# A change to a kernel

A Trainium2 kernel in Tile. Each change is traced through the code before it is run; then its result is given, and at the end why.

## The inputs

From the reference program:

~~~python
D_MODEL = 2048
BATCH = 1
SEQ = 256
DEPTH = 2
N_A = DEPTH // 2
N_B = DEPTH - N_A
N_HEADS = 16
HEAD_DIM = D_MODEL // N_HEADS
CONV_WIDTH = 3
D_FF = 4 * D_MODEL
BLOCK_Q = 128
NORM_EPS = 1e-6
kernel_name = "yoco_shortconv_stickbreaking_sandwich"
_drawn_inputs = setup_inputs
def setup_inputs(seed: int = 0) -> dict:
    key = jax.random.key(seed)
    ks = jax.random.split(key, 16)
    D = D_MODEL
    f32 = jnp.float32
    def nrm(k, shape, fan_in):
        return jax.random.normal(k, shape, f32) * (fan_in ** -0.5)
    def gain(k, shape):
        return 1.0 + 0.02 * jax.random.normal(k, shape, f32)
    return {
        "x": jax.random.normal(ks[0], (BATCH, SEQ, D), f32),
        "a_w_in": nrm(ks[1], (N_A, D, 3 * D), D),
        "a_conv_w": nrm(ks[2], (N_A, CONV_WIDTH, D), CONV_WIDTH),
        "a_w_out": nrm(ks[3], (N_A, D, D), D),
        "kv_norm_g": gain(ks[4], (D,)),
        "w_kv": nrm(ks[5], (D, 2 * D), D),
        "b_w_q": nrm(ks[6], (N_B, D, D), D),
        "b_w_o": nrm(ks[7], (N_B, D, D), D),
        "mix_pre_g": gain(ks[8], (DEPTH, D)),
        "mix_post_g": gain(ks[9], (DEPTH, D)),
        "mlp_pre_g": gain(ks[10], (DEPTH, D)),
        "mlp_post_g": gain(ks[11], (DEPTH, D)),
        "mlp_w_up": nrm(ks[12], (DEPTH, D, D_FF), D),
        "mlp_w_down": nrm(ks[13], (DEPTH, D_FF, D), D_FF),
    }
def setup_inputs(seed=0):
    import zlib
    import numpy as np
    out = dict(_drawn_inputs(seed))
    spreads = {}
    factors = {'kv_norm_g': 17.354, 'mix_post_g': 2.961, 'mlp_pre_g': 3.238, 'mlp_post_g': 3.686}
    for name, (base, spread) in spreads.items():
        noise = np.random.default_rng([zlib.crc32(name.encode()), seed]).standard_normal(out[name].shape)
        drawn = base * np.exp(spread * noise) if base else spread * noise
        out[name] = __import__('jax').numpy.asarray(drawn.astype(out[name].dtype))
    for name, factor in factors.items():
        out[name] = (out[name] * factor).astype(out[name].dtype)
    return out
~~~

## The kernel

This version passes the check below. Parts that the changes do not touch are left out, as marked.

~~~python
import numpy as np
import concourse.bass as bass
import concourse.tile as tile
from concourse import mybir
from concourse._compat import with_exitstack
F32 = mybir.dt.float32
F32R = mybir.dt.float32r
AF = mybir.ActivationFunctionType
ALU = mybir.AluOpType
P = 128
D = 2048
T = 256
NB = T // P
# ... lines 14 to 17 left out
LEAD = 6
CH = 8
CW = CH * P
HALF = CW // 2
EDGE = 4
# ... lines 23 to 31 stand in the diff
G_MIX0, G_KV, G_MIX1, G_C0, G_C1, G_C2, G_MLP0, G_MLP1 = range(8)
NG = 8
B_POST0, B_MPOST0, B_POST1, B_MPOST1 = range(4)
# ... lines 35 to 41 stand in the diff
        return View(self, [(a, b)], lambda t: t[:, a:b])
    def view(self, spans, ap):
        return View(self, spans, ap)
class View:
    def __init__(self, buf, spans, ap):
        self.buf, self.spans, self.ap = buf, spans, ap
    def w(self):
        return self.ap(self.buf.tile)
    def r(self):
        t = self.ap(self.buf.tile)
        return t.bitcast(F32) if self.buf.dt == F32R else t
    def as3(self, pattern, **sizes):
        return View(self.buf, self.spans, lambda t: self.ap(t).rearrange(pattern, **sizes))
    def bc(self, n):
        return View(self.buf, self.spans, lambda t: self.ap(t).unsqueeze(1).to_broadcast([P, n, self.spans[0][1] - self.spans[0][0]]))
    def on(self, f):
        return View(self.buf, self.spans, lambda t: f(self.ap(t)))
# ... lines 59 to 65 stand in the diff
    def __init__(self, slots):
        self.slots = slots
        self.tasks = []
        self.clock = 0.0
        self.banks = [None] * 8
        self.fifo = {c: [] for c in slots}
# ... lines 72 to 77 stand in the diff
        t.start = t.end = None
        for v in reads:
            b = v.buf
# ... lines 81 to 83 left out
            if not b.home:
                b.reads += [(p, q, t) for p, q in v.spans]
            b.users.append(t)
        for b in own:
# ... lines 88 to 93 stand in the diff
                for p, q in v.spans:
                    for a, z, w in b.writes + b.reads:
                        if a < q and p < z:
                            t.preds.add(w)
            for p, q in v.spans:
                b.writes = [e for e in b.writes if not (p <= e[0] and e[1] <= q)]
                b.reads = [e for e in b.reads if not (p <= e[0] and e[1] <= q)]
# ... lines 101 to 111 stand in the diff
        return t
    def _own(self, b, t):
        b.owner = t
        t.allocs.append(b)
        if b.bank is not None:
# ... lines 117 to 122 stand in the diff
    def place(self):
        tasks, sem = self.tasks, self.SEM
        for t in reversed(tasks):
            d = t.ideal if t.eng == "PE" and not t.side else (t.due if t.due is not None else t.ideal + 25.0)
# ... lines 127 to 133 stand in the diff
        for t in tasks:
            for b in t.allocs:
                live[b] = len(set(b.users))
        turn = {c: 0 for c in self.slots}
        ready = {e: [] for e in ("PE", "DVE", "ACT", "SP", "POOL")}
# ... lines 139 to 149 left out
        table = None
        def slot_time(t):
# ... lines 152 to 158 left out
            at = 0.0
            for c, n in need.items():
                if len(free[c]) < n:
# ... lines 162 to 167 stand in the diff
                if e == "PE":
                    cands = [t for t in lst if t.side]
                    if nxt < len(main) and main[nxt].left == 0:
# ... lines 171 to 221 left out
            for x in t.succs:
                x.left -= 1
                lat = sem if x.eng != e or t.kb else 0.0
                if x.eng == "PE" and x.side:
# ... lines 226 to 239 stand in the diff
                if not live[b] and b.bank is None and b.cls is not None:
                    free[b.cls].append((last_use[b] + sem, b.slot))
# ... lines 242 to 255 left out
def seven(stage, i, q, j):
    if stage == "up":
        return UP_SEVEN if (q, j) != (0, 0) else ()
# ... lines 259 to 266 stand in the diff
    nc = tc.nc
    ctx.enter_context(tc.manual_schedule(engines=None))
    const = ctx.enter_context(tc.tile_pool(name="const", bufs=1))
    pages = ctx.enter_context(tc.tile_pool(name="pages", bufs=1))
    psum = ctx.enter_context(tc.tile_pool(name="ps", bufs=1, space=bass.MemoryType.PSUM))
    plan = Plan(SLOTS)
    def home(shape, dt, name):
        b = Buf(None, shape, dt, name)
        b.home = True
        b.tile = const.tile(shape, dt, name=name)
        return b
    def page(cls, shape, dt, name):
        return Buf(cls, shape, dt, name)
    def bank(i, name):
        return Buf("ps", [P, 512], F32, name, bank=i)
# ... lines 282 to 284 left out
    ones = home([P, P], F32, "ones")
    later = home([P, P], F32, "later")
    causal = home([P, P], F32, "causal")
# ... lines 288 to 293 stand in the diff
    used = [0]
    def g(i, k):
        return gv.view([(i * KD + k, i * KD + k + 1)], lambda t: t[:, i, k : k + 1])
# ... lines 297 to 300 left out
    def sub(v, a, b):
        lo = v.spans[0][0]
        return v.buf.col(lo + a, lo + b)
# ... lines 304 to 311 left out
    def act(out_, in_, func, scale=1.0, bias=0.0, accum=None, **kw):
# ... lines 313 to 322 left out
    def tt(out_, a, b, op, **kw):
        return plan.task(
            "DVE", dve(width(out_)), lambda: nc.vector.tensor_tensor(out_.w(), a.r(), b.r(), op=op),
            [a, b], [out_], **kw
        )
    def stt(out_, a, s, b, op0, op1, **kw):
        return plan.task(
            "DVE", dve(width(out_)) + 0.06,
            lambda: nc.vector.scalar_tensor_tensor(out_.w(), a.r(), val(s), b.r(), op0=op0, op1=op1),
            vs(a, s, b), [out_], **kw
        )
    def ts(out_, a, s0, s1, op0, op1=None, **kw):
        def fn():
            more = {"op1": op1} if op1 is not None else {}
            nc.vector.tensor_scalar(out_.w(), a.r(), val(s0), val(s1), op0=op0, **more)
        return plan.task("DVE", dve(width(out_), False), fn, vs(a, s0, s1), [out_], **kw)
# ... lines 339 to 342 left out
    def load(out_, src, **kw):
        return plan.task("SP", 0.06, lambda: nc.sync.dma_start(out_.w(), src), [], [out_], kb=width(out_) * 0.5, **kw)
    def load_add(out_, src, **kw):
        return plan.task(
            "POOL", 1.2, lambda: nc.gpsimd.dma_start(out_.w(), src, accum_op=ALU.add), [out_], [out_],
            kb=width(out_), **kw
        )
    def store(dst, v, **kw):
        return plan.task("SP", 0.06, lambda: nc.sync.dma_start(dst, v.r()), [v], [], kb=width(v) * 0.5, **kw)
    def mm(out_, lhsT, rhs, dur, start=True, stop=True, side=False, skip=False, **kw):
        return plan.task(
            "PE", dur,
# ... lines 355 to 368 stand in the diff
    once("DVE", 0.1, lambda: nc.vector.memset(eps.tile[:], EPS), [eps.col()])
    once("DVE", 0.2, lambda: nc.vector.memset(mean.tile[:], 1.0 / D), [mean.col()])
# ... lines 371 to 382 left out
    def lower(lo, raw, hi, gain=None):
# ... lines 384 to 387 left out
    def raw_page(name):
        return page("raw", [P, CW], F32, name)
    def split(raw, name, a=0, b=CW, parts=1, gains=None):
        hi, lo = page("hi", [P, CW], F32R, "h" + name), page("lo", [P, CW], F32R, "l" + name)
        n = (b - a) // parts
        for j in range(parts):
            c = (a + j * n, a + (j + 1) * n)
            gain = gains[j] if gains else None
            act(hi.col(*c), raw.col(*c), AF.Copy, scale=1.0 if gain is None else gain)
            lower(lo.col(*c), raw.col(*c), hi.col(*c), gain)
        return hi, lo
    def chunk(w, c, name, parts=1, gains=None):
        raw = raw_page("r" + name)
# ... lines 401 to 403 left out
        return split(raw, name, parts=parts, gains=gains)
# ... lines 405 to 408 left out
    def blk(X, k, i, b):
        o = at4(k % 4, i, b)
        return X[k // 4].view([(o, o + P)], lambda t: t[:, k % 4, i, b, :])
    def both(X, k, i):
        o = at4(k % 4, i)
        return X[k // 4].view([(o, o + NB * P)], lambda t: t[:, k % 4, i, :, :])
# ... lines 415 to 454 stand in the diff
                nc.tensor.matmul(
                    ps.w(), a.w(), w.w(), start=first and j == 0, stop=last and j == 2, skip_group_check=skip
                )
        plan.task("PE", PROD, fn, [xh, xl, hi, lo] + ([] if first else [ps]), [ps])
    class Group:
        def __init__(self, name, w, base, n, X, banks, evict, ks=1, gains=None, XS=None, sevens=(), seeds=None, qbanks=None, start=None):
# ... lines 461 to 464 left out
        def acc(self, b, c):
            if (b, c) not in self.ps:
                self.ps[b, c] = bank(self.banks[b][c], f"acc{b}{c}")
                if self.seeds is not None:
                    act(self.ps[b, c].col(), self.seeds[b][c], AF.Copy)
                    self.begun.add((b, c))
            return self.ps[b, c]
# ... lines 472 to 481 left out
        def half(self, b, c, i, last):
            hi, lo = self.parts(i)
            ps = self.acc(b, c)
            for k in range(self.ks):
                a = (k if self.ks == 2 else c) * HALF
                kk = i * self.ks + k
                product(
                    ps.col(), blk(self.X, kk, 0, b), blk(self.X, kk, 1, b), hi.col(a, a + HALF), lo.col(a, a + HALF),
                    self.first((b, c)), last and k == self.ks - 1, self.seeds is not None or bool(self.sevens),
                )
        def unit(self, b, i, last=False):
            for c in range(len(self.banks[b])):
# ... lines 494 to 517 stand in the diff
            def s(f):
                return form(self.XS, j, 0, f), form(self.XS, j, 1, f)
            def q(i):
                if i not in self.qs:
                    self.qs[i] = bank(self.qbanks[i], f"q{i}")
                return self.qs[i].col()
            def prod(ps, key, xs, part, half):
                hi, lo = part
                c = slice(half * HALF, (half + 1) * HALF)
# ... lines 527 to 541 stand in the diff
            lastseven = [j for j in order if j in self.sevens][-1]
            for b in range(NB):
# ... lines 544 to 570 left out
        def finish(self, b, c):
            self.evict(b, c, self.ps.pop((b, c)).col())
# ... lines 573 to 602 left out
    def run(groups, enter=False, leave=False):
# ... lines 604 to 612 left out
        for gr, i in units[first:last]:
            if i == 0 and gr.start is not None:
                gr.start()
            for b in range(NB):
                gr.unit(b, i, i == gr.n - 1)
            if i == gr.n - 1:
                for b, c in gr.order_out():
# ... lines 620 to 630 stand in the diff
        def __init__(self, name, post, src, dst, gain=None, tbanks=(0, 1), sevens=(), last=False, then=None):
            self.name, self.src, self.dst, self.gain, self.tbanks, self.sevens, self.last = name, src, dst, gain, tbanks, sevens, last
            self.post_row, self.turn, self.then = post, 0, then
            self.ss = [small(4) for _ in range(NB)]
            self.bias = [small() for _ in range(NB)]
            self.r = [small() for _ in range(NB)]
# ... lines 637 to 654 stand in the diff
            if scale is None:
                tt(mg.col(), ps, gp, ALU.mult, soon=1.0)
# ... lines 657 to 665 left out
        def finish(self, b):
# ... lines 667 to 669 left out
            for c in range(4):
                h = self.cols(self.h[b], c)
                stt(h, self.mg[b][c].col(), r, h, ALU.mult, ALU.add, soon=2.0 + c)
                if self.last:
                    store(rows512(self.dst, b, c), h, soon=3.0 + c)
# ... lines 675 to 712 stand in the diff
            r = self.hs[b]
            if self.gain is None:
                act(r, sub(s, 0, 1), AF.Sqrt, bias=eps.col(), scale=1.0 / D)
# ... lines 716 to 719 left out
    def convolution():
        rot = {"i": -1}
# ... lines 722 to 738 stand in the diff
        w = ws["in"]
        def load_x(q):
# ... lines 741 to 765 left out
        def enter(k):
            xp, gain = xpair[k // 2].col(k % 2 * T, (k % 2 + 1) * T).as3("p (b t) -> p b t", b=NB), g(G_MIX0, k)
# ... lines 768 to 778 left out
        def statistics():
            tt(acc.col(0, T), acc.col(0, T), acc.col(T, 2 * T), ALU.add)
            ps = bank(LEAD - 1, "ms")
            mm(ps.col(0, T), mean.col(), acc.col(0, T), 0.44)
            act(rstd, ps.col(0, T), AF.Sqrt, bias=eps.col())
            recip(rstd)
# ... lines 785 to 791 stand in the diff
            v = vring()
            tt(sub(v, 2, T + 2), sx, rstd2, ALU.mult)
            c = convs()
# ... lines 795 to 801 left out
            src = sb.as3("p (b t) -> p b t", b=NB)
# ... lines 803 to 806 left out
        pss = [next_bank("lead") for _ in range(LEAD)]
# ... lines 808 to 818 left out
        for i in range(LEAD // 3, KD):
            new = []
# ... lines 821 to 832 left out
    y = convolution()
    SETS = ([[0, 1], [2, 3]], [[4, 5], [6, 7]])
# ... lines 835 to 841 stand in the diff
        return SETS[s], qset(1 - s)
# ... lines 843 to 849 stand in the diff
                    n = 2 * j + c
                    if add is None:
                        st = page("c2", [P, 512], F32, "relu")
                        act(st.col(), ps, AF.Relu, soon=1.5)
                        st = st.col()
                    else:
# ... lines 856 to 862 stand in the diff
                    else:
                        act(r.col(), tr.col(), AF.Relu, soon=4.0)
# ... lines 865 to 867 left out
                    src = r.col().as3("p (k t) -> p k t", k=4)
                    act(piece(hid, n, 0, b), src, AF.Copy, soon=9.0)
                    tt(piece(hid, n, 1, b), src, piece(hid, n, 0, b), ALU.subtract, soon=10.0)
                    raws[b] = r
# ... lines 872 to 878 stand in the diff
                gr = Group(
                    f"u{i}{q}{j}", ws[f"up{i}{q}"], j * KD, KD, before.X, banks, up_evict(j, banks),
                    XS=before.XS, sevens=seven("up", i, q, j), qbanks=qb,
                )
                run([gr], enter=(q, j) == (0, 0))
            def down_evict(j):
                def evict(b, c, ps, add=None, op=None):
# ... lines 886 to 890 left out
                    to = part[j][b][c].col()
# ... lines 892 to 898 left out
            for j in range(2):
                banks, qb = next_set()
                seeds = None if q == 0 else [[part[j][b][c].col() for c in range(2)] for b in range(NB)]
                gr = Group(
                    f"d{i}{q}{j}", ws[f"dn{i}{q}"], j * KD, KD, hid, banks, down_evict(j),
                    XS=hidS, sevens=seven("dn", i, q, j), seeds=seeds, qbanks=qb,
# ... lines 905 to 911 stand in the diff
    def sublayer(norms, j):
        return lambda b, c, ps: norms.post(b, 2 * j + c, ps)
    mix0 = Norms("mix0", B_POST0, x, hs, gain=G_MLP0, sevens=UP_SEVEN)
    kv = Norms("kv", B_MPOST0, hs, hs)
    mix1 = Norms("mix1", B_POST1, hs, hs, gain=G_MLP1, sevens=UP_SEVEN)
    end = Norms("end", B_MPOST1, hs, out, last=True)
    def two_groups(name, w, X, norms):
        grs = []
# ... lines 920 to 926 stand in the diff
    run(outs, leave=True)
    mlp(0, mix0, kv)
    W3 = T + P
# ... lines 930 to 933 left out
    def abank(name):
        kind = "z" if name == "z" else "other"
        rot[kind] += 1
        return bank((4 if kind == "z" else 6) + rot[kind] % 2, name)
    A = {}
    chain = [None]
    def tabled(t):
        if chain[0] is not None and chain[0] not in t.preds:
            t.preds.add(chain[0])
            chain[0].succs.append(t)
        chain[0] = t
# ... lines 945 to 967 stand in the diff
            [(lo, lo + P), (lo + 2 * P, lo + 3 * P)],
            lambda t: t[:, lo : lo + W3].rearrange("p (a b) -> p a b", b=P)[:, 0:3:2, :],
        )
    cc = causal.view([(0, P)], lambda t: t[:].unsqueeze(1).to_broadcast([P, 2, P]))
    def scores(hd):
        z = bank(4 + hd % 2, "z")
        def fn():
            nc.tensor.matmul(z.tile[:, :T], kview(hd, 0, P).w(), qview(hd, 0, T).w(), start=True, stop=True)
# ... lines 976 to 999 stand in the diff
        def fn():
            nc.tensor.matmul(ex.tile[:], later_r.tile[:], first.w(), start=True, stop=False)
            nc.tensor.matmul(
                ex.tile[:].rearrange("p (a t) -> p a t", a=2)[:, :, P:], ones_r.tile[:],
                second.w().rearrange("p (a t) -> p a t", a=2), start=False, stop=True,
            )
# ... lines 1006 to 1018 stand in the diff
            nc.tensor.matmul(ot.tile[:, P:T], vv[1].w(), sub(a, T, W3).w(), start=False, stop=True)
        plan.task("PE", 0.68, fn, [a] + vv, [ot.col(0, T)], side=True)
# ... lines 1021 to 1041 stand in the diff
                then()
        return evict
    def slots(j):
# ... lines 1045 to 1047 left out
        for p in (a, b):
# ... lines 1049 to 1054 left out
            if p and p - 1 < NH // 4:
                for hd in pair(p - 1):
                    mixed(hd)
# ... lines 1058 to 1063 stand in the diff
    def values(j):
        banks = [[0, 1], [2, 3]] if j else [[4, 5], [6, 7]]
        return Group(f"v{j}", ws[f"v{j}"], 0, KD, kv.X, banks, lambda b, c, ps: keep_v(b, 2 * j + c, ps), gains=k_gains(G_KV, 1))
    groups = [values(0)]
    for j in range(4):
        for i, (kind, scale) in enumerate((("k", lambda b: kv.hs[b]), ("q", lambda b: rq[b]))):
            n = 2 * j + i
            banks = [[(2 * n + b) % 4] for b in range(NB)]
# ... lines 1072 to 1076 left out
    groups[1].start = to_attention
    groups.append(values(1))
# ... lines 1079 to 1088 stand in the diff
    mlp(1, mix1, end)
    plan.settle()
    plan.place()
    table = [None]
# ... lines 1093 to 1110 left out
    ks, ns = zip(*order)
# ... lines 1112 to 1115 left out
def banded(w, cols=CW, sevens=None):
# ... lines 1117 to 1120 left out
    for gi, pairs in enumerate(sevens or ()):
# ... lines 1122 to 1127 left out
def kernel(**inputs):
# ... lines 1129 to 1141 left out
    rows = [a["mix_post_g"][0], a["mlp_post_g"][0], a["mix_post_g"][1], a["mlp_post_g"][1]]
# ... lines 1143 to 1160 left out
    ap = {
        k: nc.dram_tensor(k, v.shape, _mybir.dt.from_np(v.dtype), kind="ExternalInput").ap()
        for k, v in arrays.items()
    }
    hs = nc.dram_tensor("hs", (T, D), _mybir.dt.float32, kind="Internal").ap()
# ... lines 1166 to 1172 left out
~~~

## The check

Each version is built for the chip and then run in the instruction-level simulator with its race detector on. The run must end, and the outputs must be finite and agree with the reference within bounds. A version can fail by a data race, a semaphore race, a deadlock, NaN or inf, wrong values, a read of memory that it has not written, or a refusal by the build. The simulator fills memory that was never written with NaN and refuses most reads of bytes that still belong to an earlier tile. Tile gives a tile its slot at its first write; tiles of one tag take their slots in the order in which the code first writes them, while other ready work may be reordered; a deadlock over slots is found when the kernel is built.

## Change 1, to the kernel above

~~~diff
--- before.py
+++ after.py
@@ -23,9 +23,10 @@
 FIRST = 2
 QUARTERS = FF // D
 PAIRS = KD // 2
-SLOTS = {"raw": 6, "hi": 6, "lo": 6, "x8": 12, "c2": 15}
+SLOTS = {"raw": 8, "r2": 2, "hi": 6, "lo": 6, "x8": 8, "x4": 6, "c2": 14}
 DMA_US = 0.0034
 PROD = 0.681
+LATER = 14.0
 TABLES = {AF.Sqrt: "sqrt_and_others", AF.Exp: "exp_and_others", AF.Ln: "natural_log"}
 IN_N = [j * KD + i for i in range(KD) for j in range(3)]
 IN_ORDER = [(k, n) for k in range(KD) for n in IN_N[:LEAD]] + [(k, n) for n in IN_N[LEAD:] for k in range(KD)]
@@ -35,7 +36,7 @@
 class Buf:
     def __init__(self, cls, shape, dt, name, bank=None):
         self.cls, self.shape, self.dt, self.name, self.bank = cls, shape, dt, name, bank
-        self.slot = self.tile = self.home = None
+        self.slot = self.tile = self.home = self.closed = None
         self.writes, self.reads, self.users, self.owner = [], [], [], None
     def col(self, a=0, b=None):
         b = self.shape[1] if b is None else b
@@ -59,7 +60,7 @@
 class Task:
     __slots__ = (
         "eng", "dur", "fn", "preds", "succs", "left", "est", "deadline", "allocs", "frees", "start", "end",
-        "seq", "kb", "table", "side", "due", "ideal",
+        "seq", "kb", "table", "side", "due", "ideal", "begun", "heirs",
     )
 class Plan:
     SEM = 0.18
@@ -72,6 +73,7 @@
     def task(self, eng, dur, fn, reads=(), writes=(), side=False, soon=None, kb=0.0, table=None, own=(), after=()):
         t = Task()
         t.eng, t.dur, t.fn, t.seq = eng, dur, fn, len(self.tasks)
+        t.begun, t.heirs = set(), []
         t.preds, t.succs, t.allocs, t.kb, t.table, t.side = set(after), [], [], kb, table, side
         t.due = self.clock + soon if soon is not None else None
         t.ideal = self.clock
@@ -88,6 +90,8 @@
             self._own(b, t)
         for v in writes:
             b = v.buf
+            if b.home and b.name == "dump":
+                continue
             if b.owner is None:
                 self._own(b, t)
             else:
@@ -101,11 +105,16 @@
                 b.writes.append((p, q, t))
             b.users.append(t)
         for v in (*reads, *writes):
+            assert not v.buf.closed, v.buf.name
             if v.buf.owner.__class__ is Task:
-                t.preds.add(v.buf.owner)
+                t.begun.add(v.buf.owner)
         t.preds.discard(t)
+        t.begun -= t.preds
+        t.begun.discard(t)
         for p in t.preds:
             p.succs.append(t)
+        for p in t.begun:
+            p.heirs.append(t)
         self.tasks.append(t)
         if eng == "PE":
             self.clock += dur
@@ -117,6 +126,7 @@
             old = self.banks[b.bank]
             if old is not None:
                 t.preds.update(old.users)
+                old.closed = True
             self.banks[b.bank] = b
         elif b.cls is not None:
             self.fifo[b.cls].append(b)
@@ -127,7 +137,7 @@
             for s in t.succs:
                 d = min(d, s.deadline - t.dur - sem)
             t.deadline = d
-            t.left = len(t.preds)
+            t.left = len(t.preds) + len(t.begun)
             t.est = 0.0
         free = {c: [(0.0, i) for i in range(n)] for c, n in self.slots.items()}
         live = {}
@@ -162,6 +172,14 @@
                     return None
                 at = max(at, free[c][n - 1][0])
             return at
+        def free_to_go(x):
+            lst = ready[x.eng]
+            i = len(lst)
+            if x.eng == "SP":
+                i = 0
+                while i < len(lst) and lst[i].deadline <= x.deadline:
+                    i += 1
+            lst.insert(i, x)
         while done < len(tasks):
             best = None
             for e, lst in ready.items():
@@ -226,14 +244,12 @@
                     lat += 0.35
                 x.est = max(x.est, t.end + lat)
                 if x.left == 0:
-                    lst = ready[x.eng]
-                    if x.eng == "SP":
-                        i = 0
-                        while i < len(lst) and lst[i].deadline <= x.deadline:
-                            i += 1
-                        lst.insert(i, x)
-                    else:
-                        lst.append(x)
+                    free_to_go(x)
+            for x in t.heirs:
+                x.left -= 1
+                x.est = max(x.est, s + 0.01)
+                if x.left == 0:
+                    free_to_go(x)
             for b in t.frees:
                 live[b] -= 1
                 last_use[b] = max(last_use.get(b, 0.0), t.end)
@@ -259,8 +275,8 @@
     if stage == "dn":
         return DN_SEVEN if (q, j) != (QUARTERS - 1, 1) else ()
     return ()
-UP_SEVEN = ()
-DN_SEVEN = ()
+UP_SEVEN = (0, 1)
+DN_SEVEN = (0, 1)
 SUMS_BY_DMA = ()
 @with_exitstack
 def trunk(ctx, tc, x, xT, vecs, rows, ws, hs, out):
@@ -288,6 +304,7 @@
     ident = home([P, P], F32, "ident")
     later_r = home([P, P], F32R, "later_r")
     ones_r = home([P, P], F32R, "ones_r")
+    dump = home([P, 512], F32, "dump")
     stats = home([P, 256], F32, "stats")
     stats.home = False
     stats.owner = True
@@ -355,14 +372,15 @@
             lambda: nc.tensor.matmul(out_.w(), lhsT.w(), rhs.w(), start=start, stop=stop, skip_group_check=skip),
             [lhsT, rhs] + ([] if start else [out_]), [out_], side=side, **kw
         )
-    def transposes(ps, src, n=4):
+    def transposes(tos, srcs):
         def fn():
-            for j in range(n):
+            for j, (to, src) in enumerate(zip(tos, srcs)):
                 nc.tensor.matmul(
-                    ps.w()[:, j * P : (j + 1) * P], src.r()[:, j * P : (j + 1) * P], ident.tile[:],
-                    is_transpose=True, start=j == 0, stop=True, skip_group_check=True,
+                    to.w(), src.r(), ident.tile[:], is_transpose=True, start=j == 0, stop=True, skip_group_check=True
                 )
-        return plan.task("PE", 0.109 * n, fn, [src, ident.col()], [ps], side=True)
+        return plan.task("PE", 0.109 * len(tos), fn, srcs + [ident.col()], tos, side=True)
+    def transposed(to, src):
+        transposes([to.col(j * P, (j + 1) * P) for j in range(4)], [sub(src, j * P, (j + 1) * P) for j in range(4)])
     def once(eng, dur, fn, writes, reads=()):
         return plan.task(eng, dur, fn, reads, writes)
     plan.task("ACT", 0.1, lambda: nc.scalar.dma_start(gv.tile[:], vecs.rearrange("p (g k) -> p g k", g=NG)), [], [gv.view([(0, NG * KD)], None)])
@@ -415,40 +433,31 @@
     def piece(X, c, i, b):
         return X[c].view([(at4(k, i, b), at4(k, i, b) + P) for k in range(4)], lambda t: t[:, :, i, b, :])
     FORM = {"s2": 0, "s4": 1, "s3": 2, "s1": 3}
-    def forms_tile(name):
-        return page("x8", [P, 2, 2, 4, P], F32R, name)
     def form(XS, j, i, f):
-        p, f = j % 2, FORM[f]
-        o = ((p * 2 + i) * 4 + f) * P
-        return XS[j // 2].view([(o, o + P)], lambda t: t[:, p, i, f, :])
-    def make_forms(XS, c, pairs, r0, r1, name):
+        o = (i * 4 + FORM[f]) * P
+        return XS[j].view([(o, o + P)], lambda t: t[:, i, FORM[f], :])
+    def make_forms(XS, pairs, r0, r1, name):
+        lo, n = pairs[0] % 2, len(pairs)
         def part(r, k):
-            lo = (pairs[0] % 2) * 2
-            n = len(pairs)
             return r.view(
-                [((lo + 2 * p + k) * P, (lo + 2 * p + k + 1) * P) for p in range(n)],
-                lambda t: t.rearrange("p (q k t) -> p q k t", k=2, t=P)[:, lo // 2 : lo // 2 + n, k, :],
+                [((lo + p) * 2 * P + k * P, (lo + p) * 2 * P + (k + 1) * P) for p in range(n)],
+                lambda t: t.rearrange("p (q k t) -> p q k t", k=2, t=P)[:, lo : lo + n, k, :],
             )
         a11, a12, a21, a22 = part(r0, 0), part(r0, 1), part(r1, 0), part(r1, 1)
         tt(a22, a21, a22, ALU.subtract)
         tt(a21, a21, a11, ALU.subtract)
         tt(a11, a11, a22, ALU.subtract)
         tt(a12, a12, a11, ALU.subtract)
-        XS[c] = forms_tile(name)
-        for r, f in ((r0, 0), (r1, 2)):
-            lo, n = pairs[0] % 2, len(pairs)
-            src = r.view(
-                [(lo * 2 * P, (lo + n) * 2 * P)], lambda t: t.rearrange("p (q k t) -> p q k t", k=2, t=P)[:, lo : lo + n]
-            )
-            hi, lw = [
-                XS[c].view(
-                    [(((lo + p) * 2 + i) * 4 * P + f * P, ((lo + p) * 2 + i) * 4 * P + (f + 2) * P) for p in range(n)],
-                    lambda t, i=i: t[:, lo : lo + n, i, f : f + 2, :],
-                )
-                for i in range(2)
-            ]
-            act(hi, src, AF.Copy)
-            tt(lw, src, hi, ALU.subtract)
+        for j in pairs:
+            XS[j] = page("x4", [P, 2, 4, P], F32R, f"{name}{j}")
+            for r, f in ((r0, 0), (r1, 2)):
+                src = r.col(j % 2 * 2 * P, (j % 2 + 1) * 2 * P).as3("p (k t) -> p k t", k=2)
+                hi, lw = [
+                    XS[j].view([((i * 4 + f) * P, (i * 4 + f + 2) * P)], lambda t, i=i, f=f: t[:, i, f : f + 2, :])
+                    for i in range(2)
+                ]
+                act(hi, src, AF.Copy)
+                tt(lw, src, hi, ALU.subtract)
     def product(ps, xh, xl, hi, lo, first, last, skip):
         def fn():
             for j, (a, w) in enumerate(((xh, hi), (xh, lo), (xl, hi))):
@@ -494,24 +503,21 @@
                 self.half(b, c, i, last)
         def seven(self, j, last):
             w, base = self.w, self.base + 2 * j
-            r0, r1, r2, r3 = [raw_page(f"r{self.name}{j}{z}") for z in "abcd"]
-            by_dma = j in SUMS_BY_DMA
-            load(r0.col(), w[base], own=(r0, r1, r2, r3))
-            if by_dma:
-                load(r1.col(0, HALF), w[base + 1][:, :HALF])
-                load(
-                    r2.view([(0, CW)], lambda t: t.rearrange("p (a n) -> p a n", a=2)),
-                    w[base + 1][:, HALF:].unsqueeze(1).to_broadcast([P, 2, HALF]),
-                )
-                load_add(r2.col(), w[base])
+            r0, r1, r2 = [raw_page(f"r{self.name}{j}{z}") for z in "abc"]
+            r3 = page("r2", [P, HALF], F32, f"r{self.name}{j}d")
+            load(r0.col(), w[base], own=(r0, r1, r2))
+            load(r1.col(), w[base + 1])
+            b11, b22, b21, b12 = r0.col(0, HALF), r0.col(HALF, CW), r1.col(0, HALF), r1.col(HALF, CW)
+            t1, t2, t3, t4 = r2.col(0, HALF), r2.col(HALF, CW), b12, r3.col()
+            if j in SUMS_BY_DMA:
+                load(t1, w[base + 1][:, HALF:])
+                load_add(t1, w[base][:, :HALF])
+                load_add(t3, w[base][:, HALF:])
             else:
-                load(r1.col(), w[base + 1])
-                tt(
-                    r2.view([(0, CW)], lambda t: t.rearrange("p (a n) -> p a n", a=2)),
-                    r1.col(HALF, CW).bc(2), r0.view([(0, CW)], lambda t: t.rearrange("p (a n) -> p a n", a=2)), ALU.add,
-                )
-            tt(r3.col(0, HALF), r2.col(0, HALF), r0.col(HALF, CW), ALU.add)
-            tt(r3.col(HALF, CW), r3.col(0, HALF), r1.col(0, HALF), ALU.add)
+                tt(t1, b12, b11, ALU.add)
+                tt(t3, b12, b22, ALU.add)
+            tt(t2, t1, b22, ALU.add)
+            tt(t4, t2, b21, ALU.add)
             X, k = self.X, 2 * j
             def a(b, q):
                 return blk(X, k + q, 0, b), blk(X, k + q, 1, b)
@@ -527,15 +533,15 @@
                 product(ps, *xs, hi.col(c.start, c.stop), lo.col(c.start, c.stop), self.first(key), last, True)
             x2 = split(r2, f"{self.name}{j}c")
             prod(q(5), "q5", s("s1"), x2, 0)
-            prod(q(7), "q7", s("s3"), x2, 1)
+            prod(q(6), "q6", s("s2"), x2, 1)
             x0 = split(r0, f"{self.name}{j}a")
             prod(q(1), "q1", a(0, 0), x0, 0)
             prod(self.acc(0, 1).col(), (0, 1), s("s4"), x0, 1)
-            x3 = split(r3, f"{self.name}{j}d")
-            prod(q(6), "q6", s("s2"), x3, 0)
-            prod(self.acc(1, 0).col(), (1, 0), a(1, 1), x3, 1)
-            x1 = split(r1, f"{self.name}{j}b", 0, HALF)
+            x1 = split(r1, f"{self.name}{j}b")
+            prod(q(7), "q7", s("s3"), x1, 1)
             prod(self.acc(0, 0).col(), (0, 0), a(0, 1), x1, 0)
+            x3 = split(r3, f"{self.name}{j}d", 0, HALF)
+            prod(self.acc(1, 0).col(), (1, 0), a(1, 1), x3, 0)
         def mixed(self):
             order = turns(self.sevens, PAIRS)
             self.qs = {}
@@ -620,11 +626,14 @@
                     gr.finish(b, c)
         if leave:
             gr = groups[-1]
-            for b in range(NB):
-                for c in range(2):
-                    for i in range(gr.n - EDGE, gr.n):
-                        gr.half(b, c, i, i == gr.n - 1)
-                    gr.finish(b, c)
+            for c in range(2):
+                for i in range(gr.n - EDGE, gr.n):
+                    gr.half(0, c, i, i == gr.n - 1)
+                gr.finish(0, c)
+            for i in range(gr.n - EDGE, gr.n):
+                gr.unit(1, i, i == gr.n - 1)
+            for c in range(2):
+                gr.finish(1, c)
     def rows512(ap, b, c):
         return ap[b * P : (b + 1) * P, c * 512 : (c + 1) * 512]
     class Norms:
@@ -637,18 +646,19 @@
             self.sq = [small(4) for _ in range(NB)]
             self.hs = [small() for _ in range(NB)]
             self.mg = [[None] * 4 for _ in range(NB)]
-            self.X, self.XS, self.raw = [None] * 4, [None] * 4, {}
+            self.X, self.XS, self.raw, self.tr = [None] * 4, {}, {}, {}
             self.h = None
         def prepare(self):
-            self.gpost = page("x8", [P, D], F32, "gpost")
-            load(self.gpost.col(), rows[self.post_row])
-            self.h = [page("x8", [P, D], F32, f"hh{b}") for b in range(NB)]
+            self.gpost = [page("x4", [P, CW], F32, "gpost") for _ in range(2)]
+            for z, t in enumerate(self.gpost):
+                load(t.col(), rows[self.post_row][:, z * CW : (z + 1) * CW])
+            self.h = [[page("x4", [P, CW], F32, f"hh{b}{z}") for z in range(2)] for b in range(NB)]
             for b in range(NB):
-                load(self.h[b].col(), self.src[b * P : (b + 1) * P, :])
+                for z, t in enumerate(self.h[b]):
+                    load(t.col(), self.src[b * P : (b + 1) * P, z * CW : (z + 1) * CW])
         def cols(self, t, c):
-            return t.col(c * 512, (c + 1) * 512)
+            return t[c // 2].col(c % 2 * 512, (c % 2 + 1) * 512)
         def post(self, b, c, ps, scale=None):
-            dump = page("c2", [P, 512], F32, "dump")
             mg = self.mg[b][c] = page("c2", [P, 512], F32, "mg")
             act(dump.col(), ps, AF.Square, scale=1.0 if scale is None else scale, accum=sub(self.ss[b], c, c + 1), soon=1.0)
             gp = self.cols(self.gpost, c)
@@ -675,38 +685,63 @@
                 else:
                     self.enter(b, c, h)
             if not self.last:
-                store(self.dst[b * P : (b + 1) * P, :], self.h[b].col(), soon=25.0)
+                for z, t in enumerate(self.h[b]):
+                    store(self.dst[b * P : (b + 1) * P, z * CW : (z + 1) * CW], t.col(), soon=25.0)
                 self.squares(b)
                 if b == NB - 1:
                     for c in sorted({j // 2 for j in self.sevens}):
-                        make_forms(self.XS, c, [j for j in self.sevens if j // 2 == c], self.raw[0, c], self.raw[1, c], "us")
+                        make_forms(self.XS, [j for j in self.sevens if j // 2 == c], self.raw[0, c], self.raw[1, c], "us")
         def enter(self, b, c, h):
             if self.X[c] is None:
                 self.X[c] = operand(f"u{c}")
-            ps = bank(self.tbanks[self.turn % len(self.tbanks)], "tr")
-            self.turn += 1
-            transposes(ps.col(), h)
             if any(j // 2 == c for j in self.sevens):
                 self.raw[b, c] = page("c2", [P, 512], F32, "uraw")
-            if self.gain is None:
-                src = ps.col().as3("p (k t) -> p k t", k=4)
-                act(piece(self.X, c, 0, b), src, AF.Copy)
-                tt(piece(self.X, c, 1, b), src, piece(self.X, c, 0, b), ALU.subtract)
+            def new():
+                self.turn += 1
+                return bank(self.tbanks[(self.turn - 1) % (len(self.tbanks) if b else 2)], "tr")
+            def turned(k, src, bs):
+                wide = len(bs) == NB
+                hi, lw = [both(self.X, k, i) if wide else blk(self.X, k, i, bs[0]) for i in range(2)]
+                src = src.as3("p (b t) -> p b t", b=NB) if wide else src
+                gain = g(self.gain, k)
+                act(hi, src, AF.Copy, scale=gain)
+                stt(lw, src, gain, hi, ALU.mult, ALU.subtract)
+            def raw(k, src, b):
+                if (b, c) in self.raw and k // 2 in self.sevens:
+                    act(self.raw[b, c].col(k % 4 * P, (k % 4 + 1) * P), src, AF.Copy, scale=g(self.gain, k), soon=20.0)
+            ks = range(4 * c, 4 * c + 4)
+            if c == 0 or self.gain is None:
+                ps = new()
+                transposes([ps.col(j * P, (j + 1) * P) for j in range(4)], [sub(h, j * P, (j + 1) * P) for j in range(4)])
+                if self.gain is None:
+                    src = ps.col().as3("p (k t) -> p k t", k=4)
+                    act(piece(self.X, c, 0, b), src, AF.Copy)
+                    tt(piece(self.X, c, 1, b), src, piece(self.X, c, 0, b), ALU.subtract)
+                    return
+                for k in ks:
+                    turned(k, ps.col(k % 4 * P, (k % 4 + 1) * P), (b,))
+                for k in ks:
+                    raw(k, ps.col(k % 4 * P, (k % 4 + 1) * P), b)
                 return
-            for k in range(4 * c, 4 * c + 4):
-                j = k % 4
-                src, gain = ps.col(j * P, (j + 1) * P), g(self.gain, k)
-                act(blk(self.X, k, 0, b), src, AF.Copy, scale=gain)
-                stt(blk(self.X, k, 1, b), src, gain, blk(self.X, k, 0, b), ALU.mult, ALU.subtract)
-            if (b, c) in self.raw:
-                for k in range(4 * c, 4 * c + 4):
-                    if k // 2 in self.sevens:
-                        j = k % 4
-                        act(self.raw[b, c].col(j * P, (j + 1) * P), ps.col(j * P, (j + 1) * P), AF.Copy, scale=g(self.gain, k), soon=4.0)
+            if b == 0:
+                self.wait = getattr(self, "wait", {})
+                self.wait[c] = h
+                return
+            pss = [new(), new()]
+            for z in range(2):
+                transposes(
+                    [pss[z].col((m * NB + e) * P, (m * NB + e + 1) * P) for m in range(2) for e in range(NB)],
+                    [sub((self.wait[c], h)[e], (2 * z + m) * P, (2 * z + m + 1) * P) for m in range(2) for e in range(NB)],
+                )
+                for m in range(2):
+                    turned(4 * c + 2 * z + m, pss[z].col(m * NB * P, (m + 1) * NB * P), (0, 1))
+            for k in ks:
+                for e in range(NB):
+                    o = (k % 2 * NB + e) * P
+                    raw(k, pss[k % 4 // 2].col(o, o + P), e)
         def squares(self, b):
             s = self.sq[b]
             for c in range(4):
-                dump = page("c2", [P, 512], F32, "dump")
                 act(dump.col(), self.cols(self.h[b], c), AF.Square, accum=sub(s, c, c + 1), soon=25.0)
             tt(sub(s, 0, 2), sub(s, 0, 2), sub(s, 2, 4), ALU.add)
             tt(sub(s, 0, 1), sub(s, 0, 1), sub(s, 1, 2), ALU.add)
@@ -722,17 +757,17 @@
         def next_bank(name):
             rot["i"] += 1
             return bank(rot["i"] % 8, name)
-        store_a, store_b, store_c = [page("x8", [P, D], F32, f"tmp{z}") for z in "abc"]
-        def ring(buf, base, n, cols):
+        stores = [page("x4", [P, CW], F32, f"tmp{z}") for z in range(5)]
+        def ring(places):
             at = {"i": -1}
             def take():
                 at["i"] += 1
-                o = base + at["i"] % n * cols
-                return buf.col(o, o + cols)
+                return places[at["i"] % len(places)]
             return take
-        sums, halves = ring(store_a, 0, LEAD + 2, T), ring(store_b, 0, 3, T)
-        convs, vring = ring(store_b, 3 * T, 2, T), ring(store_c, 0, 2, T + 2)
-        rstd, rstd2 = store_b.col(5 * T, 6 * T), store_b.col(6 * T, 7 * T)
+        quarter = [stores[z].col(q * T, (q + 1) * T) for z in range(4) for q in range(4)]
+        vplaces = [stores[4].col(z * (T + 2), (z + 1) * (T + 2)) for z in range(2)]
+        sums, halves, convs, vring = ring(quarter[:8]), ring(quarter[8:11]), ring(quarter[11:13]), ring(vplaces)
+        rstd, rstd2 = quarter[13], quarter[14]
         u = [operand(f"u{c}") for c in range(4)]
         acc = page("c2", [P, 2 * T], F32, "sumsq")
         xpair, wsplit = {}, {}
@@ -785,7 +820,7 @@
             tt(rstd2, rstd, rstd, ALU.mult)
             state["scale"] = True
         for o in (0, T + 2):
-            v = store_c.col(o, o + 2)
+            v = stores[4].col(o, o + 2)
             plan.task("DVE", 0.1, lambda v=v: nc.vector.memset(v.w(), 0.0), [], [v])
         def conv_tile(i, sx, sc, sb):
             tt(sx, sx, sc, ALU.mult)
@@ -835,7 +870,7 @@
     def qset(s):
         (a, b), (c, d) = SETS[s]
         return {5: a, 7: b, 1: c, 6: d}
-    side = {"set": 0}
+    side = {"set": 1}
     def next_set():
         s = side["set"]
         side["set"] = 1 - s
@@ -843,7 +878,7 @@
     def mlp(i, before, after):
         part = [[[None] * 2 for _ in range(NB)] for _ in range(2)]
         for q in range(QUARTERS):
-            hid, hidS, raws = [None] * 4, [None] * 4, {}
+            hid, hidS, raws = [None] * 4, {}, {}
             dn_sevens = sorted({p for j in range(2) for p in seven("dn", i, q, j)})
             def up_evict(j, banks):
                 def evict(b, c, ps, add=None, op=None):
@@ -856,7 +891,7 @@
                         st = add
                         tt(st, ps, add, op, soon=1.5)
                     tr = bank(banks[b][c], "tr")
-                    transposes(tr.col(), st)
+                    transposed(tr, st)
                     r = page("c2", [P, 512], F32, "hid")
                     if add is None:
                         act(r.col(), tr.col(), AF.Square, soon=4.0)
@@ -872,7 +907,7 @@
                     if b == NB - 1:
                         pairs = [p for p in dn_sevens if p // 2 == n]
                         if pairs:
-                            make_forms(hidS, n, pairs, raws[0], raws[1], "hs")
+                            make_forms(hidS, pairs, raws[0], raws[1], "hs")
                 return evict
             for j in range(2):
                 banks, qb = next_set()
@@ -905,7 +940,7 @@
                 )
                 leave = (q, j) == (QUARTERS - 1, 1)
                 if leave:
-                    after.tbanks = [SETS[side["set"]][b][c] for b in range(2) for c in range(2)]
+                    after.tbanks = [banks[b][c] for b in range(NB) for c in range(2)]
                 if q == QUARTERS - 1 and j == 0:
                     after.prepare()
                 run([gr], leave=leave)
@@ -920,7 +955,7 @@
         for j in range(2):
             banks, _ = next_set()
             grs.append(Group(f"{name}{j}", w, j * KD, KD, X, banks, sublayer(norms, j)))
-        norms.tbanks = [SETS[side["set"]][b][c] for b in range(2) for c in range(2)]
+        norms.tbanks = [banks[b][c] for b in range(NB) for c in range(2)]
         return grs
     outs = two_groups("o", ws["out"], y, mix0)
     outs[0].start = mix0.prepare
@@ -945,23 +980,22 @@
         return t
     def to_attention():
         masks()
-        A["k"] = page("x8", [P, D], F32, "kT")
-        A["q"] = page("x8", [P, D], F32, "qT")
-        A["l"] = page("x8", [P, D], F32, "lb")
+        A["k"] = [page("x4", [P, CW], F32, "kT") for _ in range(2)]
+        A["q"] = page("x4", [P, CW], F32, "qT")
+        A["l"] = [page("x4", [P, CW], F32, "lb") for _ in range(3)] + [page("c2", [P, 512], F32, "lb") for _ in range(2)]
         A["g"] = page("x8", [P, D], F32R, "gone")
-        A["l2"] = [page("c2", [P, 512], F32, "lb") for _ in range(3)]
+        A["t"], A["m"] = [page("c2", [P, 512], F32, z) for z in ("tk", "lm")]
         for b in range(NB):
             r = small()
             ts(r, kv.hs[b], float(P) ** -0.5, None, ALU.mult)
             rq.append(r)
     def kview(hd, a, b):
-        o0 = (hd // 4) % 2 * 4 * T + hd % 4 * T
-        return A["k"].col(o0 + a, o0 + b)
+        return A["k"][(hd // 4) % 2].col(hd % 4 * T + a, hd % 4 * T + b)
     def qview(hd, a, b):
         return A["q"].col(hd % 4 * T + a, hd % 4 * T + b)
     def lb(hd):
         i = hd % 8
-        return A["l"].col(i * W3, (i + 1) * W3) if i < 5 else A["l2"][i - 5].col(0, W3)
+        return A["l"][i // 2].col(i % 2 * W3, (i % 2 + 1) * W3) if i < 6 else A["l"][i - 3].col(0, W3)
     def diagonal(v_):
         lo = v_.spans[0][0]
         return v_.buf.view(
@@ -976,24 +1010,24 @@
             nc.tensor.matmul(z.tile[:, T:W3], kview(hd, P, T).w(), qview(hd, P, T).w(), start=True, stop=True)
         plan.task("PE", 0.68, fn, [kview(hd, 0, T), qview(hd, 0, T)], [z.col(0, W3)], side=True)
         e = lb(hd)
-        act(e, z.col(0, W3), AF.Abs, soon=2.0)
-        tabled(act(e, e, AF.Exp, scale=-1.0, soon=3.0))
+        act(e, z.col(0, W3), AF.Abs, soon=LATER + 2.0)
+        tabled(act(e, e, AF.Exp, scale=-1.0, soon=LATER + 3.0))
         logs[hd] = z, e
     def log_sigmoids(hds):
         for hd in hds:
             z, e = logs[hd]
             zz = z.col(0, W3)
-            tabled(act(e, e, AF.Ln, bias=1.0, soon=4.0))
-            stt(e, zz, 0.0, e, ALU.min, ALU.subtract, soon=5.0)
-            lm = A["q"].col(3 * 512, 3 * 512 + W3)
-            tt(lm, e, zz, ALU.subtract, soon=6.0)
-            tt(diagonal(lm), diagonal(lm), cc, ALU.mult, soon=7.0)
+            tabled(act(e, e, AF.Ln, bias=1.0, soon=LATER + 4.0))
+            stt(e, zz, 0.0, e, ALU.min, ALU.subtract, soon=LATER + 5.0)
+            lm = A["m"].col(0, W3)
+            tt(lm, e, zz, ALU.subtract, soon=LATER + 6.0)
+            tt(diagonal(lm), diagonal(lm), cc, ALU.mult, soon=LATER + 7.0)
             f0 = hd % 2 * 512
             first, second = A["g"].col(f0, f0 + 512), A["g"].col(1024 + f0, 1024 + f0 + T)
             gone[hd] = first, second
             for part, src, n in ((first, sub(lm, 0, T), T), (second, sub(lm, T, W3), P)):
-                act(sub(part, 0, n), src, AF.Copy, soon=8.0)
-                tt(sub(part, n, 2 * n), src, sub(part, 0, n), ALU.subtract, soon=9.0)
+                act(sub(part, 0, n), src, AF.Copy, soon=LATER + 8.0)
+                tt(sub(part, n, 2 * n), src, sub(part, 0, n), ALU.subtract, soon=LATER + 9.0)
     def weights(hd):
         e, (first, second) = logs[hd][1], gone.pop(hd)
         ex, ey = abank("ex"), abank("ey")
@@ -1006,13 +1040,13 @@
             nc.tensor.matmul(ey.tile[:, :T], later_r.tile[:], second.w(), start=True, stop=True)
         plan.task("PE", 0.5, fn, [first, second, later_r.col(), ones_r.col()], [ex.col(), ey.col(0, T)], side=True)
         for a in range(2):
-            tt(sub(e, 0, T), sub(e, 0, T), ex.col(a * T, (a + 1) * T), ALU.add, soon=2.0)
-            tt(sub(e, T, W3), sub(e, T, W3), ey.col(a * P, (a + 1) * P), ALU.add, soon=3.0)
-        tabled(act(e, e, AF.Exp, soon=4.0))
-        tt(diagonal(e), diagonal(e), cc, ALU.mult, soon=5.0)
-    def mixed(hd):
+            tt(sub(e, 0, T), sub(e, 0, T), ex.col(a * T, (a + 1) * T), ALU.add, soon=LATER + 2.0)
+            tt(sub(e, T, W3), sub(e, T, W3), ey.col(a * P, (a + 1) * P), ALU.add, soon=LATER + 3.0)
+        tabled(act(e, e, AF.Exp, soon=LATER + 4.0))
+        tt(diagonal(e), diagonal(e), cc, ALU.mult, soon=LATER + 5.0)
+    def mixed(hd, at=None):
         a = logs.pop(hd)[1]
-        ot = abank("o")
+        ot = abank("o") if at is None else bank(at, "o")
         vv = [v[b][hd // 4].col(hd % 4 * P, (hd % 4 + 1) * P) for b in range(NB)]
         def fn():
             nc.tensor.matmul(ot.tile[:, :T], vv[0].w(), sub(a, 0, T).w(), start=True, stop=False)
@@ -1021,21 +1055,23 @@
         if o[hd // 4] is None:
             o[hd // 4] = operand("o4")
         src = ot.col(0, T).as3("p (b t) -> p b t", b=NB)
-        act(both(o, hd, 0), src, AF.Copy, soon=2.0)
-        tt(both(o, hd, 1), src, both(o, hd, 0), ALU.subtract, soon=3.0)
+        act(both(o, hd, 0), src, AF.Copy, soon=LATER + 2.0)
+        tt(both(o, hd, 1), src, both(o, hd, 0), ALU.subtract, soon=LATER + 3.0)
     def keep_v(b, c, ps):
         v[b][c] = page("c2", [P, 512], F32, "v")
-        act(v[b][c].col(), ps, AF.Copy, scale=kv.hs[b], soon=2.0)
+        if b == 0 or c < 2:
+            act(v[b][c].col(), ps, AF.Copy, scale=kv.hs[b], soon=2.0)
+        else:
+            ts(v[b][c].col(), ps, kv.hs[b], None, ALU.mult, soon=2.0)
     def heads_of(j, kind, scale, then=None):
         def evict(b, c, ps):
-            t = A["q"].col(2 * 512, 3 * 512)
+            t = A["t"].col()
             act(t, ps, AF.Copy, scale=scale(b), soon=1.0)
             tr = abank("tr")
-            transposes(tr.col(), t)
-            base = (j % 2 * 4 * T) if kind == "k" else 0
-            to = A[kind].view(
-                [(base + m * T + b * P, base + m * T + (b + 1) * P) for m in range(4)],
-                lambda s: s[:, base : base + 4 * T].rearrange("p (k t) -> p k t", k=4)[:, :, b * P : (b + 1) * P],
+            transposed(tr, t)
+            to = (A["k"][j % 2] if kind == "k" else A["q"]).view(
+                [(m * T + b * P, m * T + (b + 1) * P) for m in range(4)],
+                lambda s: s[:, :].rearrange("p (k t) -> p k t", k=4)[:, :, b * P : (b + 1) * P],
             )
             copy(to, tr.col().as3("p (k t) -> p k t", k=4), soon=2.5)
             if b == 1 and then:
@@ -1058,6 +1094,7 @@
         if j == 3:
             for hd in pair(b):
                 weights(hd)
+            tabled(plan.task("ACT", 0.05, lambda: None, table=TABLES[AF.Sqrt]))
             A["rest"] = [hd for p in range(NH // 4, NH // 2) for hd in pair(p)]
     def k_gains(i, tiles):
         return lambda c: [g(i, (c * tiles + m) % KD) for m in range(tiles)]
@@ -1079,10 +1116,10 @@
     def keep_v1(b, c, ps):
         keep_v(b, 2 + c, ps)
         if (b, c) == (1, 1):
-            for hd in A["rest"]:
-                mixed(hd)
+            for n, hd in enumerate(A["rest"]):
+                mixed(hd, 4 + n % 4)
     groups[-1].evict = keep_v1
-    side["set"] = 1
+    side["set"] = 0
     wos = two_groups("wo", ws["wo"], o, mix1)
     wos[0].start = mix1.prepare
     run(groups + wos, enter=True, leave=True)
~~~

### Trace

1. Hunks in order.
 - `SLOTS`: raw 6→8, new r2 = 2, x8 12→8, new x4 = 6, c2 15→14. New `LATER`, used only in `soon=`.
 - `Buf.closed`, `Task.begun` and `heirs`: an owner edge becomes start-to-start. A replaced bank is closed and asserted on.
 - `UP_SEVEN`, `DN_SEVEN` become `(0, 1)`.
 - `dump` becomes one home tile, exempt from tracking in the plan.
 - `transposes` takes lists; `transposed` is the old form.
 - `form`/`make_forms` use one x4 page per pair.
 - `seven` uses r0, r1, r2 raw and r3 in r2.
 - The leave order, `Norms` halves and `enter` pairing change.
 - Convolution scratch becomes five x4 pages.
 - `side` starts at 1, and at 0 before `wo`; `tbanks` become the group's own banks.
 - Attention pages, `keep_v`, `mixed(at)` and an empty ACT task.

2. Space, in bytes per partition. raw 8·4096 = 32768, r2 2·2048 = 4096, hi and lo 24576 each, x8 8·8192 = 65536, x4 6·4096 = 24576, c2 14·2048 = 28672. Sum 204800. The `dump` home adds 2048: 206848. Visible homes are six [P,P] tiles (3072) and `stats` (1024); `gv` has 8·16 floats (512). With a [P,P] `mean` (512) and a small `eps`, the total is about 212000. The Trainium skill (SBUF) gives about 208 KiB usable, 212992. It fits with under 1 KiB left; the declarations of `gv`, `eps` and `mean` are left out.

3. Start-to-start edges. Can a second write reach a page or bank before its slot is free? An heir's `left` includes `len(t.begun)`, and it drops only in `for x in t.heirs`, with `x.est = max(x.est, s + 0.01)`. The owner itself waits on `old.users` through `preds`, or on a free slot. In `load(r1...)` the owner is the r0 load, which allocates r0, r1 and r2 together. Data order still comes from the overlap lists in `preds`. `t.begun -= t.preds` avoids a double edge. Closed.

4. `dump` is skipped by `continue`, so it has no owner and no plan order. Its writers, `post` and `squares`, are both ACT, and nobody reads it. Real ordering is Tile's, which sees the accesses to the tile. No hazard.

5. Product algebra, since sevens are now switched on. Old code: r2 = [b12+b11 | b12+b22], r3 = [r2₀+b22 | r3₀+b21]. New code: t1 = b12+b11, then `tt(t3, b12, b22)` overwrites b12 after t1 has read it, t2 = t1+b22, t4 = t2+b21. Products: q5 = s1·t1, q6 = s2·t2 (`x2`, half 1), q7 = s3·t3 (`x1`, half 1), acc(0,0) takes b21 (`x1`, half 0), acc(1,0) takes t4 (`x3`, half 0). Each equals the old product. `split(r3, ..., 0, HALF)` reads just the 512 columns r3 has. The final combinations lie in left-out lines.

6. Forms. For pairs 0 and 1, c = 0, `lo` = 0, n = 2: the four subtractions cover the 512-column raw page. `XS[j]` is [P,2,4,P], 4096 bytes. `form` reads offset `(i * 4 + FORM[f]) * P`, matching the writes at f = 0..1 and 2..3. `XS` and `hidS` became dictionaries passed by reference and filled before the later group's sevens. `raws[b]` holds the latest page of that b; correctness needs c-major eviction, whose order is left out for mixed groups. This remains open.

7. `Norms.enter`. For c = 0, each b gets its own transpose bank and writes `blk`; raw pages are filled for k = 0..3, all in pairs 0 and 1. For c = 1..3, b = 0 stores h in `self.wait`. At b = 1, bank z has columns `(m * NB + e) * P`, so k = 4c+2z+m reads 256 columns as (b t), matching `both`. At c = 3, z = 1, m = 1: k = 15. The h pages stay live because plan users include the late transposes. The start flag clears bits once, and each transpose writes a different region.

8. Transpose banks. On leave, block 0 finishes both halves before block 1's edge units. For b = 0, `new` cycles over two entries, `banks[0]`, whose accumulators have already been read. Block 1 may use all four after `gr.finish(1, c)`. Could a closed bank be touched? With `side` at 1, outs use sets 1 then 0; mix0 transposes in set 0 while up00 uses set 1. Sixteen calls later d31 uses set 0, so kv transposes in banks 0–3 while `values(0)` takes 4–7. For wo, sets 0 then 1, and mlp 1 begins in set 0. Consistent.

9. x8 peak of 8. Convolution: u 4, y 4. Outs: y 4, mix0.X 4. MLP: X 4, hid 4. Attention: kv.X 4, `gone` 1, o for heads 0–7 is 2, so 7; o[2] and o[3] come after `values(1)` evicts, when kv.X has no further users. wo: o 4 and mix1.X 4. No class cycle.

10. x4 peak of 6. Prepare takes gpost 2 and h 4. XS is written after the last block's posts, so gpost has freed. In the last quarter hidS (2) delays some h loads, but d30's sevens release them without needing h. Attention: k 2, q 1, l 3. The k and q pages free after the last `scores` and the l pages through the rest heads' `mixed` calls, all recorded before wo's prepare. Closed.

11. c2 of 14. Attention: v 8, l 2, t and m 2, giving 12. In the MLP, part is 8, with relu/hid/raw pages and the mixed temporaries besides; the latter are left out, so a tight margin cannot be counted. The last quarter replaces parts with mg, and `dump` no longer takes a page.

12. Attention and scratch indices. `lb`: i = 0..5 uses halves of three 1024-column pages (768 used), i = 6, 7 gives `A["l"][3]` and `[4]`. `lm` uses 384 of 512. k and q views address 4·256 columns. Scratch: eight sums, halves 8–10, convs 11–12, rstd 13, rstd2 14; v places end at 516. `mixed(hd, 4 + n % 4)` uses 4–7 after all scores and weights of the rest are recorded, while values(1) holds 0–3.

13. Engines. `keep_v` for b = 1, c ≥ 2 is a VectorE tensor_scalar from PSUM with an SBUF scalar, which the Trainium skill (PSUM) allows with a single PSUM tensor input. The empty ACT task only orders a table choice; its emission is left out.

14. Forecast: no failure is established. The riskiest new access is t3 written over b12; t1's earlier recorded read and the overlap edge close it. What remains open is space, c2 slots and mixed eviction order in left-out lines. A pass is most likely, with a slot deadlock or space refusal next.

Verdict before the run: it passes the check (chance of passing: 75 in 100).

### Result

The version passed the check. It also gave the right result on a Trainium2 chip.

## Why change 1 passed

A near version deadlocked:

~~~text
DeadlockException: Deadlock detected!
Tile tr_9088 (needed by I-9089, InstMatmult from kernel.py::376) is waiting for a slot of tag 'b2' of pool 'ps' (bufs=1); all of that tag's slots are held by acc10_8643.
Tile rv012_9155 (needed by I-9156, InstDMACopy from kernel.py::359) is waiting for a slot of tag 'raw7' of pool 'pages' (bufs=1); all of that tag's slots are held by rv04_8934.
If the tiles on a line above must be live at the same time, raise bufs= for their tag or give some of them another tag.
  line 1202, in kernel: with _tile.TileContext(nc) as tc:
~~~

From that version to this one:

~~~diff
--- before.py
+++ after.py
@@ -37,5 +37,5 @@
     def __init__(self, cls, shape, dt, name, bank=None):
         self.cls, self.shape, self.dt, self.name, self.bank = cls, shape, dt, name, bank
-        self.slot = self.tile = self.home = None
+        self.slot = self.tile = self.home = self.closed = None
         self.writes, self.reads, self.users, self.owner = [], [], [], None
     def col(self, a=0, b=None):
@@ -106,4 +106,5 @@
             b.users.append(t)
         for v in (*reads, *writes):
+            assert not v.buf.closed, v.buf.name
             if v.buf.owner.__class__ is Task:
                 t.begun.add(v.buf.owner)
@@ -126,4 +127,5 @@
             if old is not None:
                 t.preds.update(old.users)
+                old.closed = True
             self.banks[b.bank] = b
         elif b.cls is not None:
@@ -697,5 +699,5 @@
             def new():
                 self.turn += 1
-                return bank(self.tbanks[(self.turn - 1) % len(self.tbanks)], "tr")
+                return bank(self.tbanks[(self.turn - 1) % (len(self.tbanks) if b else 2)], "tr")
             def turned(k, src, bs):
                 wide = len(bs) == NB
~~~

The place where it could most easily have broken is the bank that `enter` takes for a transpose of block 0. The new leave order finishes both halves of block 0, then runs `gr.unit(1, i, i == gr.n - 1)`. Meanwhile `after.tbanks = [banks[b][c] for b in range(NB) for c in range(2)]` names the group's own four banks, so entries 2 and 3 still hold block 1's open accumulators.

The line that keeps it right is `return bank(self.tbanks[(self.turn - 1) % (len(self.tbanks) if b else 2)], "tr")`: with b = 0 only the two evicted banks are used.

In the near version the index ran over all four. With no gain, `kv` turns all four column blocks of block 0, and the third turn reaches entry 2. The message shows this: `tr_9088` waits for tag `'b2'`, held by `acc10_8643`, the accumulator of block 1, half 0. That accumulator is still needed by later products recorded after the transpose, so the slot order cannot be met. The wait on `'raw7'` is likely a consequence.

The rule (from the message and the code): here a bank has one slot and `manual_schedule` fixes each engine's order, so a new tile may not be first written ahead of a use of the old tile that comes later on the same engine. The added `closed` assertion would report such a use while the plan is recorded; that is not run.

The trace in hindsight. Step 8 decided it: "For b = 0, `new` cycles over two entries, `banks[0]`, whose accumulators have already been read." That is the real protection.

Step 7 is too broad: storing `h` in `self.wait` for c = 1..3 holds only for norms with a gain. `kv` has none, so `if c == 0 or self.gain is None:` makes it transpose all four column blocks of block 0 at once, which is the path that deadlocked in the near version.

Step 2's total rests on left-out homes, step 6's on the mixed eviction order, and step 11's on unlisted temporaries; step 13 left the empty ACT task's emission open. The result settles all of these for this build and the tested inputs. The chip's right result is separate evidence.

To carry over. When transposes reuse a running group's own PSUM banks, check for each block that only banks whose accumulators have had their last recorded use are taken.
